# A change to a kernel

A Trainium2 kernel in Tile. Each change is traced through the code before it is run; then its result is given, and at the end why.

## The inputs

From the reference program:

~~~python
D_MODEL = 1024
BATCH = 1
SEQ = 512
DEPTH = 2
POOL_WINDOWS = (2, 4, 8, 16)
POOL_GROUP = 128
POOL_WIDTH = POOL_GROUP * len(POOL_WINDOWS)
ATTN_HEADS = 8
HEAD_DIM = 64
ATTN_WIDTH = ATTN_HEADS * HEAD_DIM
MOBA_BLOCK = 256
MOBA_TOPK = 3
Q_CHUNK = 64
RNN_BLOCKS = 10
RNN_BLOCK = 128
RNN_WIDTH = RNN_BLOCKS * RNN_BLOCK
RNN_CONV = 4
RG_C = 8.0
D_FF = 2816
FFN_CONV = 3
EPS = 1e-6
NEG_INF = -1e30
N_EVEN = (DEPTH + 1) // 2
N_ODD = DEPTH // 2
kernel_name = "hybrid_pool_moba_rglru_convffn"
_drawn_inputs = setup_inputs
def setup_inputs(seed: int = 0) -> dict:
    key = jax.random.key(seed)
    ks = jax.random.split(key, 24)
    f32 = jnp.float32
    nrm = lambda k, shape, s: jax.random.normal(k, shape, f32) * s
    u = jax.random.uniform(ks[16], (N_ODD, RNN_WIDTH), f32, minval=0.9, maxval=0.999)
    a0 = u ** (1.0 / RG_C)
    return {
        "x": nrm(ks[0], (BATCH, SEQ, D_MODEL), 1.0),
        "norm_mix": 1.0 + nrm(ks[1], (DEPTH, D_MODEL), 0.05),
        "norm_ffn": 1.0 + nrm(ks[2], (DEPTH, D_MODEL), 0.05),
        "pa_w_in": nrm(ks[3], (N_EVEN, D_MODEL, POOL_WIDTH + 3 * ATTN_WIDTH), D_MODEL ** -0.5),
        "pa_pool_w": nrm(ks[4], (N_EVEN, len(POOL_WINDOWS), POOL_GROUP, POOL_GROUP), POOL_GROUP ** -0.5),
        "pa_pool_scale": 1.0 + nrm(ks[5], (N_EVEN, POOL_WIDTH), 0.1),
        "pa_q_gain": 1.0 + nrm(ks[6], (N_EVEN, HEAD_DIM), 0.05),
        "pa_k_gain": 1.0 + nrm(ks[7], (N_EVEN, HEAD_DIM), 0.05),
        "pa_w_out": nrm(ks[8], (N_EVEN, POOL_WIDTH + ATTN_WIDTH, D_MODEL), (POOL_WIDTH + ATTN_WIDTH) ** -0.5),
        "rg_w_in": nrm(ks[9], (N_ODD, D_MODEL, 2 * RNN_WIDTH), D_MODEL ** -0.5),
        "rg_conv_w": nrm(ks[10], (N_ODD, RNN_CONV, RNN_WIDTH), RNN_CONV ** -0.5),
        "rg_conv_b": nrm(ks[11], (N_ODD, RNN_WIDTH), 0.01),
        "rg_w_a": nrm(ks[12], (N_ODD, RNN_BLOCKS, RNN_BLOCK, RNN_BLOCK), RNN_BLOCK ** -0.5),
        "rg_b_a": nrm(ks[13], (N_ODD, RNN_WIDTH), 0.01),
        "rg_w_x": nrm(ks[14], (N_ODD, RNN_BLOCKS, RNN_BLOCK, RNN_BLOCK), RNN_BLOCK ** -0.5),
        "rg_b_x": nrm(ks[15], (N_ODD, RNN_WIDTH), 0.01),
        "rg_lambda": jnp.log(a0) - jnp.log1p(-a0),
        "rg_w_out": nrm(ks[17], (N_ODD, RNN_WIDTH, D_MODEL), RNN_WIDTH ** -0.5),
        "ffn_w_in": nrm(ks[18], (DEPTH, D_MODEL, 2 * D_FF), D_MODEL ** -0.5),
        "ffn_conv_w": nrm(ks[19], (DEPTH, FFN_CONV, 2 * D_FF), FFN_CONV ** -0.5),
        "ffn_conv_b": nrm(ks[20], (DEPTH, 2 * D_FF), 0.01),
        "ffn_w_out": nrm(ks[21], (DEPTH, D_FF, D_MODEL), D_FF ** -0.5),
    }
def setup_inputs(seed=0):
    import zlib
    import numpy as np
    out = dict(_drawn_inputs(seed))
    spreads = {}
    factors = {'pa_q_gain': 5.427,
     'pa_k_gain': 5.878,
     'rg_b_a': 64.0,
     'rg_b_x': 57.636,
     'ffn_conv_b': 5.215,
     'rg_conv_b': 2.929}
    for name, (base, spread) in spreads.items():
        noise = np.random.default_rng([zlib.crc32(name.encode()), seed]).standard_normal(out[name].shape)
        drawn = base * np.exp(spread * noise) if base else spread * noise
        out[name] = __import__('jax').numpy.asarray(drawn.astype(out[name].dtype))
    for name, factor in factors.items():
        out[name] = (out[name] * factor).astype(out[name].dtype)
    return out
~~~

## The kernel

This version passes the check below.

~~~python
from contextlib import ExitStack
import numpy as np
import concourse.bass as bass
import concourse.tile as tile
from concourse import mybir
from concourse._compat import with_exitstack
from concourse.masks import make_identity
F32 = mybir.dt.float32
F32R = mybir.dt.float32r
AF = mybir.ActivationFunctionType
ALU = mybir.AluOpType
AX = mybir.AxisListType
P = 128
S = 512
D = 1024
KD = D // P
EPS = 1e-6
NB = S // P
H = 8
DH = 64
NPAIR = H // 2
WINDOWS = (2, 4, 8, 16)
PADW = 16
RB = 10
FF = 2816
NF = FF // P
BIG = 1e30
PC = {}
_n = 0
for _name, _w in (("nm0", 8), ("nf0", 8), ("nm1", 8), ("nf1", 8), ("ps", 4), ("qg", 1), ("kg", 1),
                  ("rcw", 40), ("rcb", 10), ("ba", 10), ("bx", 10), ("lam", 10)):
    PC[_name] = _n
    _n += _w
NPA = _n
@with_exitstack
def tile_trunk(ctx: ExitStack, tc: tile.TileContext, xT, par, fpar, w_v, w_q, w_k, w_u, w_pool, w_po, w_ao,
               f0_in, f0_out, r_in, r_ax, r_out, f1_in, f1_out, out):
    nc = tc.nc
    cst = ctx.enter_context(tc.tile_pool(name="cst", bufs=1))
    wp = ctx.enter_context(tc.tile_pool(name="wp", bufs=3))
    xp = ctx.enter_context(tc.tile_pool(name="xp", bufs=1))
    sm = ctx.enter_context(tc.tile_pool(name="sm", bufs=4))
    pp = ctx.enter_context(tc.tile_pool(name="pp", bufs=4, space=bass.MemoryType.PSUM))
    cur = {}
    def T(tag, dt=F32):
        return cur["tp"].tile([P, S], dt, name=tag, tag=tag, bufs=cur["bufs"][tag])
    def phase(name, **bufs):
        if cur:
            cur["cm"].__exit__(None, None, None)
        cur["cm"] = tc.tile_pool(name=name, bufs=1)
        cur["tp"] = cur["cm"].__enter__()
        cur["bufs"] = bufs
    def N(name, bufs):
        return xp.tile([P, S], F32, name=name, tag=name, bufs=bufs)
    def XG(name, dt=F32R):
        return xp.tile([P, S], dt, name=name, tag=name, bufs=1)
    def MM(name):
        return pp.tile([P, S], F32, name=name, tag="mm", bufs=4)
    def AT(name):
        return pp.tile([P, S], F32, name=name, tag="at", bufs=4)
    def f(t):
        return t.bitcast(F32)
    prm = cst.tile([P, NPA], F32, name="prm")
    nc.sync.dma_start(prm, par)
    def pc(name, i=0):
        c = PC[name] + i
        return prm[:, c:c + 1]
    X = [cst.tile([P, S], F32, name=f"x{d}") for d in range(KD)]
    ident = cst.tile([P, P], F32, name="ident")
    make_identity(nc, ident)
    ones = cst.tile([P, 1], F32, name="ones")
    nc.vector.memset(ones, 1.0)
    epst = cst.tile([P, 1], F32, name="epst")
    nc.vector.memset(epst, EPS)
    fprm = cst.tile([P, 2 * 2 * NF * 4], F32, name="fprm")
    def wload(src, n):
        raw = wp.tile([P, 1024], F32, name="wraw", bufs=4)[:, :n]
        nc.sync.dma_start(raw, src)
        hi = wp.tile([P, 1024], F32R, name="whi", bufs=3)[:, :n]
        lo = wp.tile([P, 1024], F32R, name="wlo", bufs=3)[:, :n]
        nc.scalar.copy(hi, raw)
        nc.vector.tensor_sub(lo, raw, f(hi))
        return hi, lo
    def mm3(ps, sh, sl, mh, ml, start, stop):
        nc.tensor.matmul(ps, lhsT=sh, rhs=mh, start=start, stop=False, skip_group_check=True)
        nc.tensor.matmul(ps, lhsT=sh, rhs=ml, start=False, stop=False, skip_group_check=True)
        nc.tensor.matmul(ps, lhsT=sl, rhs=mh, start=False, stop=stop, skip_group_check=True)
    def split_of(src, scale, hi, lo):
        if scale is None:
            nc.scalar.copy(hi, src)
            nc.vector.tensor_sub(lo, src, f(hi))
        else:
            nc.scalar.activation(hi, src, AF.Copy, scale=scale)
            nc.vector.scalar_tensor_tensor(lo, src, scale, f(hi), op0=ALU.mult, op1=ALU.subtract)
        return hi, lo
    class Norm:
        def __init__(self, gain):
            self.gain = gain
            self.xh, self.xl = {}, {}
            self.ss = None
        def tile_done(self, d):
            hi = XG(f"xh{d}")
            lo = XG(f"xl{d}")
            g = pc(self.gain, d)
            nc.scalar.activation(hi, X[d], AF.Copy, scale=g)
            nc.vector.scalar_tensor_tensor(lo, X[d], g, f(hi), op0=ALU.mult, op1=ALU.subtract)
            self.xh[d], self.xl[d] = hi, lo
            if self.ss is None:
                self.ss = N("ss", 1)
                nc.scalar.activation(self.ss, X[d], AF.Square)
            else:
                sq = N("sq", 3)
                nc.scalar.activation(sq, X[d], AF.Square)
                nc.gpsimd.tensor_tensor(self.ss, self.ss, sq, op=ALU.add)
        def finish(self, bc=True):
            st = AT("st")
            for b in range(NB):
                nc.tensor.matmul(st[:, b:b + 1], lhsT=self.ss[:, b * P:(b + 1) * P], rhs=ones, start=True, stop=True)
            sd = sm.tile([P, NB], F32, name="sd")
            nc.scalar.activation(sd, st[:, :NB], AF.Sqrt, scale=1.0 / D, bias=epst)
            self.r = sm.tile([P, NB], F32, name="rt")
            nc.vector.reciprocal(self.r, sd)
            ps = AT("bc")
            for b in range(NB):
                nc.tensor.transpose(ps[:, b * P:(b + 1) * P], self.r[:, b:b + 1].to_broadcast([P, P]), ident)
            self.bc = N("rbc", 1)
            nc.scalar.copy(self.bc, ps)
    def up_tile(norm, src, name):
        wh, wl = wload(src, 1024)
        ps = MM(name)
        for k in range(KD):
            c = slice(k * P, (k + 1) * P)
            mm3(ps, wh[:, c], wl[:, c], norm.xh[k], norm.xl[k], k == 0, k == KD - 1)
        return ps
    def down(src_chunks, yh, yl, after):
        nk = len(yh)
        for d in range(KD):
            ps = MM("dn")
            k = 0
            for src, n in src_chunks(d):
                wh, wl = wload(src, n * P)
                for i in range(n):
                    c = slice(i * P, (i + 1) * P)
                    mm3(ps, wh[:, c], wl[:, c], yh[k], yl[k], k == 0, k == nk - 1)
                    k += 1
            nc.vector.tensor_tensor(X[d], ps, X[d], op=ALU.add)
            after(d)
    phase("mix0", v=8, qka=18, hn=5, dist=1, bias=2, lg=4, pm=2)
    n0 = Norm("nm0")
    def tok_proj(src, get):
        ps = [get(f"tk{b}") for b in range(NB)]
        for k2 in range(KD // 2):
            if src is w_v:
                for d in (2 * k2, 2 * k2 + 1):
                    nc.sync.dma_start(X[d], xT[d * P:(d + 1) * P, :])
                    n0.tile_done(d)
            wh, wl = wload(src[k2], 1024)
            for kk in range(2):
                k = 2 * k2 + kk
                c = slice(kk * S, (kk + 1) * S)
                for b in range(NB):
                    t = slice(b * P, (b + 1) * P)
                    mm3(ps[b], n0.xh[k][:, t], n0.xl[k][:, t], wh[:, c], wl[:, c], k == 0, k == KD - 1)
        return ps
    vps = tok_proj(w_v, MM)
    n0.finish()
    VH, VL = [], []
    for b in range(NB):
        hi, lo = split_of(vps[b], n0.r[:, b:b + 1], T("v", F32R), T("v", F32R))
        VH.append(hi)
        VL.append(lo)
    dist = T("dist")
    nc.gpsimd.iota(dist, pattern=[[-1, S]], base=S - P, channel_multiplier=1, allow_small_or_imprecise_dtypes=True)
    def heads(src, get, g):
        ps = tok_proj(src, get)
        nrm = []
        for b in range(NB):
            r = n0.r[:, b:b + 1]
            sq = T("lg")
            nc.scalar.activation(sq, ps[b], AF.Square, scale=r)
            s8 = sm.tile([P, H], F32, name="s8")
            nc.vector.tensor_reduce(s8, sq.rearrange("p (h c) -> p h c", h=H), axis=AX.X, op=ALU.add)
            sd = sm.tile([P, H], F32, name="sd8")
            nc.scalar.activation(sd, s8, AF.Sqrt, scale=1.0 / DH, bias=epst)
            ri = sm.tile([P, H], F32, name="ri8")
            nc.vector.reciprocal(ri, sd)
            rr = sm.tile([P, H], F32, name="rr8")
            nc.vector.tensor_scalar(rr, ri, r, None, op0=ALU.mult)
            t = T("hn")
            nc.vector.tensor_tensor(t.rearrange("p (h c) -> p h c", h=H), ps[b].rearrange("p (h c) -> p h c", h=H),
                                    rr[:, :, None].to_broadcast([P, H, DH]), op=ALU.mult)
            nrm.append(t)
        hi, lo = [], []
        for hp in range(NPAIR):
            tp_ = AT("tp")
            for b in range(NB):
                nc.tensor.transpose(tp_[:, b * P:(b + 1) * P], nrm[b][:, hp * P:(hp + 1) * P], ident)
            a, b_ = split_of(tp_, g, T("qka", F32R), T("qka", F32R))
            hi.append(a)
            lo.append(b_)
        return hi, lo
    qg8 = cst.tile([P, 1], F32, name="qg8")
    nc.vector.tensor_scalar(qg8, pc("qg"), -(DH ** -0.5), None, op0=ALU.mult)
    QH, QL = heads(w_q, AT, qg8)
    KH, KL = heads(w_k, MM, pc("kg"))
    AH, AL = [], []
    for hp in range(NPAIR):
        ah, al = T("qka", F32R), T("qka", F32R)
        for s in range(2):
            h = 2 * hp + s
            rows = slice(s * DH, (s + 1) * DH)
            slope = 2.0 ** (-8.0 * (h + 1) / H)
            bias = T("bias")
            nc.gpsimd.tensor_scalar(bias, dist, slope, None, op0=ALU.mult)
            nc.gpsimd.affine_select(bias, bias, pattern=[[-1, S]], compare_op=ALU.is_ge, fill=BIG, base=S - P,
                                    channel_multiplier=1)
            av = AT("av")
            for b in range(NB):
                if b % 2 == 0:
                    ph = cur["tp"].tile([P, NB, 2 * P], F32R, name="pth", tag="pth", bufs=2)
                    pl = cur["tp"].tile([P, NB, 2 * P], F32R, name="ptl", tag="ptl", bufs=2)
                o = slice((b % 2) * P, (b % 2 + 1) * P)
                w = (b + 1) * P
                t = slice(b * P, w)
                sp = AT("s")
                mm3(sp[:, :w], QH[hp][rows, t], QL[hp][rows, t], KH[hp][rows, :w], KL[hp][rows, :w], True, True)
                lg = T("lg")
                mn = sm.tile([P, 1], F32, name="mn")
                nc.vector.tensor_tensor_reduce(lg[:, :w], sp[:, :w], bias[:, S - w:], 1.0, 3e38, op0=ALU.add,
                                               op1=ALU.min, accum_out=mn)
                su = sm.tile([P, 1], F32, name="su")
                nc.scalar.activation(lg[:, :w], lg[:, :w], AF.Exp, scale=-1.0, bias=mn, accum_out=su)
                ri = sm.tile([P, 1], F32, name="ri")
                nc.vector.reciprocal(ri, su)
                nc.vector.tensor_scalar(lg[:, :w], lg[:, :w], ri, None, op0=ALU.mult)
                tr = AT("tr")
                for kb in range(b + 1):
                    c = slice(kb * P, (kb + 1) * P)
                    nc.tensor.transpose(tr[:, c], lg[:, c], ident)
                trv = tr[:, :w].rearrange("p (k q) -> p k q", q=P)
                nc.scalar.copy(ph[:, :b + 1, o], trv)
                nc.vector.tensor_sub(pl[:, :b + 1, o], trv, f(ph[:, :b + 1, o]))
                if b % 2:
                    c = slice(hp * P, (hp + 1) * P)
                    for kb in range(b + 1):
                        o = P if kb == b else 0
                        mm3(av[:, (b - 1) * P + o:w], VH[kb][:, c], VL[kb][:, c], ph[:, kb, o:], pl[:, kb, o:],
                            kb == 0, kb == b)
            nc.scalar.copy(ah[rows, :], av[rows, :])
            nc.vector.tensor_sub(al[rows, :], av[rows, :], f(ah[rows, :]))
        AH.append(ah)
        AL.append(al)
    cinv = cst.tile([P, PADW], F32, name="cinv")
    nc.gpsimd.iota(cinv, pattern=[[1, PADW]], base=1, channel_multiplier=0, allow_small_or_imprecise_dtypes=True)
    nc.vector.reciprocal(cinv, cinv)
    ub = [cur["tp"].tile([P, PADW + S], F32, name=f"ub{i}") for i in range(3)]
    for u in ub:
        nc.gpsimd.memset(u[:, :PADW], 0.0)
    pwh, pwl = None, None
    PH, PL = [], []
    M = []
    for g, win in enumerate(WINDOWS):
        ps = up_tile(n0, w_u[g], "u")
        u = ub[0]
        nc.vector.tensor_tensor(u[:, PADW:], ps, n0.bc, op=ALU.mult)
        src = u
        step = 1
        i = 0
        while step < win:
            dst = ub[1 + i % 2]
            nc.gpsimd.tensor_tensor(dst[:, PADW:], src[:, PADW:], src[:, PADW - step:PADW + S - step], op=ALU.add)
            src = dst
            step *= 2
            i += 1
        m = T("hn")
        nc.vector.scalar_tensor_tensor(m, src[:, PADW:], 1.0 / win, u[:, PADW:], op0=ALU.mult, op1=ALU.subtract)
        e = sm.tile([P, PADW], F32, name="edge")
        nc.vector.tensor_tensor(e[:, :win], src[:, PADW:PADW + win], cinv[:, :win], op=ALU.mult)
        nc.vector.tensor_tensor(m[:, :win], e[:, :win], u[:, PADW:PADW + win], op=ALU.subtract)
        M.append(m)
    pwh, pwl = wload(w_pool, 4 * P)
    for g in range(4):
        pps = MM("pp")
        c = slice(g * P, (g + 1) * P)
        mh, ml = split_of(M[g], None, T("pm", F32R), T("pm", F32R))
        mm3(pps, pwh[:, c], pwl[:, c], mh, ml, True, True)
        hi, lo = split_of(pps, pc("ps", g), XG(f"xh{g}"), XG(f"xl{g}"))
        PH.append(hi)
        PL.append(lo)
    for d2 in range(KD // 2):
        wh, wl = wload(w_po[d2], 1024)
        for dd in range(2):
            d = 2 * d2 + dd
            ps = MM("po")
            for k in range(4):
                c = slice((dd * 4 + k) * P, (dd * 4 + k + 1) * P)
                mm3(ps, wh[:, c], wl[:, c], PH[k], PL[k], k == 0, k == 3)
            nc.vector.tensor_tensor(X[d], ps, X[d], op=ALU.add)
    nc.sync.dma_start(fprm, fpar)
    nf = Norm("nf0")
    for d2 in range(KD // 2):
        wh, wl = wload(w_ao[d2], 1024)
        for dd in range(2):
            d = 2 * d2 + dd
            ps = MM("ao")
            for k in range(4):
                c = slice((dd * 4 + k) * P, (dd * 4 + k + 1) * P)
                mm3(ps, wh[:, c], wl[:, c], AH[k], AL[k], k == 0, k == 3)
            nc.vector.tensor_tensor(X[d], ps, X[d], op=ALU.add)
            nf.tile_done(d)
    nf.finish()
    def ffn(layer, norm, w_in, w_out, after):
        def conv(m):
            c0 = (layer * 2 * NF + m) * 4
            cw = [fprm[:, c0 + i:c0 + i + 1] for i in range(4)]
            ps = up_tile(norm, w_in[m], "up")
            z = T("z")
            nc.vector.tensor_tensor(z, ps, norm.bc, op=ALU.mult)
            a = T("a")
            nc.scalar.activation(a, z, AF.Identity, scale=cw[2], bias=cw[3])
            for sh, w in ((1, cw[1]), (2, cw[0])):
                nc.vector.scalar_tensor_tensor(a[:, sh:], z[:, :S - sh], w, a[:, sh:], op0=ALU.mult, op1=ALU.add)
            return a
        for h0 in range(2):
            half(layer, norm, w_in, w_out[h0], h0 * NF // 2, conv, after if h0 else (lambda d: None))
    def half(layer, norm, w_in, w_out, j0, conv, after):
        yh, yl = [], []
        for j in range(j0, j0 + NF // 2):
            g = conv(NF + j)
            gg = T("gg")
            nc.scalar.activation(gg, g, AF.Gelu_apprx_tanh)
            u = conv(j)
            y = T("y")
            nc.vector.tensor_tensor(y, u, gg, op=ALU.mult)
            hi, lo = split_of(y, None, T("yy", F32R), T("yy", F32R))
            yh.append(hi)
            yl.append(lo)
        def chunks(d):
            return [(w_out[d][:, o * P:(o + n) * P], n) for o, n in ((0, 6), (6, 5))]
        down(chunks, yh, yl, after)
    phase("ffn0", z=4, a=4, gg=2, y=2, yy=30)
    n1 = Norm("nm1")
    ffn(0, nf, f0_in, f0_out, n1.tile_done)
    n1.finish()
    phase("mix1", z=3, a=2, xrs=4, r=6, i=2, bb=5, h=10, yy=20)
    lam = prm[:, PC["lam"]:PC["lam"] + RB]
    sc = [cst.tile([P, RB], F32, name=f"sc{i}") for i in range(5)]
    nc.scalar.activation(sc[0], lam, AF.Abs)
    nc.scalar.activation(sc[0], sc[0], AF.Exp, scale=-1.0)
    nc.vector.tensor_scalar(sc[1], sc[0], 2.0, None, op0=ALU.add)
    nc.vector.reciprocal(sc[1], sc[1])
    nc.vector.tensor_tensor(sc[1], sc[0], sc[1], op=ALU.mult)
    nc.vector.tensor_tensor(sc[2], sc[1], sc[1], op=ALU.mult)
    nc.vector.memset(sc[3], 1.0 / 17.0)
    for n in range(7, -1, -1):
        nc.vector.tensor_tensor(sc[3], sc[3], sc[2], op=ALU.mult)
        nc.vector.tensor_scalar(sc[3], sc[3], 1.0 / (2 * n + 1), None, op0=ALU.add)
    nc.vector.tensor_tensor(sc[3], sc[3], sc[1], op=ALU.mult)
    nc.vector.tensor_scalar(sc[4], lam, -1.0, 0.0, op0=ALU.mult, op1=ALU.max)
    nc.vector.scalar_tensor_tensor(sc[4], sc[3], 2.0, sc[4], op0=ALU.mult, op1=ALU.add)
    c8 = cst.tile([P, RB], F32, name="c8")
    c4 = cst.tile([P, RB], F32, name="c4")
    nc.vector.tensor_scalar(c8, sc[4], -8.0, None, op0=ALU.mult)
    nc.vector.tensor_scalar(c4, sc[4], 4.0, None, op0=ALU.mult)
    HS = []
    order = mybir.DependencyInfo(mybir.DependencyClass.NoSync, mybir.DependencyReason.DATA)
    def behind(ins, prev):
        tc.add_manual_dep(ins.ins, prev.ins.name, order, reason="one table set at a time")
    GRP = 5
    for g0 in range(0, RB, GRP):
        R, BB = [], []
        last = None
        for n in range(g0, g0 + GRP):
            ps = up_tile(n1, r_in[RB + n], "xr")
            z = T("z")
            nc.vector.tensor_tensor(z, ps, n1.bc, op=ALU.mult)
            cw = [pc("rcw", 4 * n + i) for i in range(4)]
            a = T("a")
            nc.scalar.activation(a, z, AF.Identity, scale=cw[3], bias=pc("rcb", n))
            for sh in range(1, 4):
                nc.vector.scalar_tensor_tensor(a[:, sh:], z[:, :S - sh], cw[3 - sh], a[:, sh:], op0=ALU.mult,
                                               op1=ALU.add)
            xh, xl = split_of(a, None, T("xrs", F32R), T("xrs", F32R))
            if n % 2 == 0:
                gwh, gwl = wload(r_ax[n // 2], 4 * P)
            gt = []
            for s in range(2):
                c = slice((2 * (n % 2) + s) * P, (2 * (n % 2) + s + 1) * P)
                gp = AT("gp")
                mm3(gp, gwh[:, c], gwl[:, c], xh, xl, True, True)
                o = T("r" if s == 0 else "i")
                last = nc.scalar.activation(o, gp, AF.Sigmoid, bias=pc("ba" if s == 0 else "bx", n))
                gt.append(o)
            bb = T("bb")
            nc.vector.tensor_tensor(bb, gt[1], a, op=ALU.mult)
            R.append(gt[0])
            BB.append(bb)
        TA, A = [], []
        for i in range(GRP):
            t = T("h")
            ins = nc.scalar.activation(t, R[i], AF.Tanh, scale=c4[:, g0 + i:g0 + i + 1])
            behind(ins, last)
            TA.append(t)
            last2 = ins
        for i in range(GRP):
            ins = nc.scalar.activation(R[i], R[i], AF.Exp, scale=c8[:, g0 + i:g0 + i + 1])
            behind(ins, last2)
            A.append(R[i])
            last3 = ins
        for i in range(GRP):
            h = TA[i]
            ins = nc.scalar.activation(h, h, AF.Sqrt)
            behind(ins, last3)
            nc.vector.scalar_tensor_tensor(h, A[i], 1.0, h, op0=ALU.add, op1=ALU.mult)
            nc.vector.tensor_tensor(h, h, BB[i], op=ALU.mult)
            nc.vector.tensor_tensor_scan(h, A[i], h, 0.0, op0=ALU.mult, op1=ALU.add)
            HS.append(h)
    yh, yl = [], []
    for n in range(RB):
        ps = up_tile(n1, r_in[n], "gt")
        z = T("z")
        nc.vector.tensor_tensor(z, ps, n1.bc, op=ALU.mult)
        nc.scalar.activation(z, z, AF.Gelu_apprx_tanh)
        nc.vector.tensor_tensor(z, HS[n], z, op=ALU.mult)
        hi, lo = split_of(z, None, T("yy", F32R), T("yy", F32R))
        yh.append(hi)
        yl.append(lo)
    nf1 = Norm("nf1")
    down(lambda d: [(r_out[d][:, o * P:(o + 5) * P], 5) for o in (0, 5)], yh, yl, nf1.tile_done)
    nf1.finish()
    phase("ffn1", z=4, a=4, gg=2, y=2, yy=30)
    def store(d):
        nc.sync.dma_start(out[d * P:(d + 1) * P, :], X[d])
    ffn(1, nf1, f1_in, f1_out, store)
    cur["cm"].__exit__(None, None, None)
def _lhs(w, mt):
    k, m = w.shape[0] // P, mt
    return np.ascontiguousarray(w.reshape(k, P, m, P).transpose(2, 1, 0, 3).reshape(m, P, k * P))
def _rows(w):
    k = w.shape[0] // P
    n = w.shape[1]
    return np.ascontiguousarray(w.reshape(k // 2, 2, P, n).transpose(0, 2, 1, 3).reshape(k // 2, P, 2 * n))
def _two(w):
    return np.stack([_lhs(w[:FF // 2], KD), _lhs(w[FF // 2:], KD)])
def _half(w):
    t = w.reshape(4, P, 4, 2, P).transpose(2, 1, 3, 0, 4)
    return np.ascontiguousarray(t.reshape(4, P, 8 * P))
def _col(v):
    return v.reshape(-1, P).T
def _layout(i):
    a = {k: np.asarray(v) for k, v in i.items()}
    par = np.concatenate(
        [_col(a["norm_mix"][0]), _col(a["norm_ffn"][0]), _col(a["norm_mix"][1]), _col(a["norm_ffn"][1]),
         _col(a["pa_pool_scale"][0]),
         np.concatenate([a["pa_q_gain"][0], a["pa_q_gain"][0]])[:, None],
         np.concatenate([a["pa_k_gain"][0], a["pa_k_gain"][0]])[:, None],
         a["rg_conv_w"][0].reshape(4, RB, P).transpose(2, 1, 0).reshape(P, 40),
         _col(a["rg_conv_b"][0]), _col(a["rg_b_a"][0]), _col(a["rg_b_x"][0]), _col(a["rg_lambda"][0])], axis=1)
    fp = []
    for l in range(2):
        cw = a["ffn_conv_w"][l].reshape(3, 2 * NF, P)
        cb = a["ffn_conv_b"][l].reshape(1, 2 * NF, P)
        fp.append(np.concatenate([cw, cb], axis=0).transpose(2, 1, 0).reshape(P, 2 * NF * 4))
    win = a["pa_w_in"][0]
    wout = a["pa_w_out"][0]
    rax = np.stack([a["rg_w_a"][0], a["rg_w_x"][0]], axis=1)
    rax = rax.reshape(RB // 2, 4, P, P).transpose(0, 2, 1, 3).reshape(RB // 2, P, 4 * P)
    arrays = [
        a["x"][0].T, par, np.concatenate(fp, axis=1),
        _rows(win[:, 1536:2048]), _rows(win[:, 512:1024]), _rows(win[:, 1024:1536]), _lhs(win[:, :512], 4),
        a["pa_pool_w"][0].transpose(1, 0, 2).reshape(P, 4 * P), _half(wout[:512]), _half(wout[512:]),
        _lhs(a["ffn_w_in"][0], 2 * NF), _two(a["ffn_w_out"][0]),
        _lhs(a["rg_w_in"][0], 2 * RB), rax, _lhs(a["rg_w_out"][0], KD),
        _lhs(a["ffn_w_in"][1], 2 * NF), _two(a["ffn_w_out"][1]),
    ]
    return [np.ascontiguousarray(t) for t in arrays]
def kernel(**inputs):
    import concourse.bacc as _bacc
    from concourse.bass_utils import run_bass_kernel_spmd as _run
    nc = _bacc.Bacc("TRN2", target_bir_lowering=False, num_devices=1)
    arrays, args = {}, []
    for n, t in enumerate(_layout(inputs)):
        arrays[f"in_{n}_dram"] = t
        args.append(nc.dram_tensor(f"in_{n}_dram", t.shape, mybir.dt.from_np(t.dtype), kind="ExternalInput").ap())
    args.append(nc.dram_tensor("out_0_dram", (D, S), F32, kind="ExternalOutput").ap())
    with tile.TileContext(nc) as tc:
        tile_trunk(tc, *args)
    r = _run(nc, [arrays], core_ids=[0])
    return np.ascontiguousarray(r.results[0]["out_0_dram"].T).reshape(1, S, D)
~~~

## The check

Each version is built for the chip and then run in the instruction-level simulator with its race detector on. The run must end, and the outputs must be finite and agree with the reference within bounds. A version can fail by a data race, a semaphore race, a deadlock, NaN or inf, wrong values, a read of memory that it has not written, or a refusal by the build. The simulator fills memory that was never written with NaN and refuses most reads of bytes that still belong to an earlier tile. Tile gives a tile its slot at its first write; tiles of one tag take their slots in the order in which the code first writes them, while other ready work may be reordered; a deadlock over slots is found when the kernel is built.

## Change 1, to the kernel above

~~~diff
--- before.py
+++ after.py
@@ -32,6 +32,10 @@
     PC[_name] = _n
     _n += _w
 NPA = _n
+GRP = 5
+RG_ORDER = [("x", 0), ("x", 1), ("g", 0), ("x", 2), ("x", 3), ("g", 1), ("x", 4), ("x", 5), ("g", 2), ("x", 6), ("x", 7),
+            ("g", 3), ("x", 8), ("x", 9)] + [("g", n) for n in range(4, RB)]
+RAW, WB, AHEAD = 3, 4, 2
 @with_exitstack
 def tile_trunk(ctx: ExitStack, tc: tile.TileContext, xT, par, fpar, w_v, w_q, w_k, w_u, w_pool, w_po, w_ao,
                f0_in, f0_out, r_in, r_ax, r_out, f1_in, f1_out, out):
@@ -40,12 +44,11 @@
     wp = ctx.enter_context(tc.tile_pool(name="wp", bufs=3))
     xp = ctx.enter_context(tc.tile_pool(name="xp", bufs=1))
     sm = ctx.enter_context(tc.tile_pool(name="sm", bufs=4))
-    pp = ctx.enter_context(tc.tile_pool(name="pp", bufs=4, space=bass.MemoryType.PSUM))
     cur = {}
     def T(tag, dt=F32):
         return cur["tp"].tile([P, S], dt, name=tag, tag=tag, bufs=cur["bufs"][tag])
     def phase(name, **bufs):
-        if cur:
+        if "cm" in cur:
             cur["cm"].__exit__(None, None, None)
         cur["cm"] = tc.tile_pool(name=name, bufs=1)
         cur["tp"] = cur["cm"].__enter__()
@@ -54,10 +57,16 @@
         return xp.tile([P, S], F32, name=name, tag=name, bufs=bufs)
     def XG(name, dt=F32R):
         return xp.tile([P, S], dt, name=name, tag=name, bufs=1)
+    def PS(name, tag):
+        return cur["pp"].tile([P, S], F32, name=name, tag=tag, bufs=cur["banks"][tag])
     def MM(name):
-        return pp.tile([P, S], F32, name=name, tag="mm", bufs=4)
-    def AT(name):
-        return pp.tile([P, S], F32, name=name, tag="at", bufs=4)
+        return PS(name, "mm")
+    def psum(name, **banks):
+        if "pp" in cur:
+            cur["pm"].__exit__(None, None, None)
+        cur["pm"] = tc.tile_pool(name=name, bufs=1, space=bass.MemoryType.PSUM)
+        cur["pp"] = cur["pm"].__enter__()
+        cur["banks"] = banks
     def f(t):
         return t.bitcast(F32)
     prm = cst.tile([P, NPA], F32, name="prm")
@@ -66,6 +75,8 @@
         c = PC[name] + i
         return prm[:, c:c + 1]
     X = [cst.tile([P, S], F32, name=f"x{d}") for d in range(KD)]
+    for d in range(KD):
+        nc.sync.dma_start(X[d], xT[d * P:(d + 1) * P, :])
     ident = cst.tile([P, P], F32, name="ident")
     make_identity(nc, ident)
     ones = cst.tile([P, 1], F32, name="ones")
@@ -73,13 +84,49 @@
     epst = cst.tile([P, 1], F32, name="epst")
     nc.vector.memset(epst, EPS)
     fprm = cst.tile([P, 2 * 2 * NF * 4], F32, name="fprm")
-    def wload(src, n):
-        raw = wp.tile([P, 1024], F32, name="wraw", bufs=4)[:, :n]
+    chunks = []
+    for src in (w_q, w_k, w_v, w_u):
+        chunks += [(src[i], 1024) for i in range(4)]
+    chunks.append((w_pool, 4 * P))
+    for src in (w_po, w_ao):
+        chunks += [(src[i], 1024) for i in range(4)]
+    def ffn_chunks(w_in, w_out):
+        for h in range(2):
+            for j in range(h * NF // 2, (h + 1) * NF // 2):
+                chunks.extend([(w_in[NF + j], 1024), (w_in[j], 1024)])
+            for d in range(KD):
+                chunks.extend([(w_out[h][d][:, :6 * P], 6 * P), (w_out[h][d][:, 6 * P:], 5 * P)])
+    ffn_chunks(f0_in, f0_out)
+    for kind, n in RG_ORDER:
+        if kind == "x":
+            chunks.append((r_in[RB + n], 1024))
+            if n % 2 == 0:
+                chunks.append((r_ax[n // 2], 4 * P))
+        else:
+            chunks.append((r_in[n], 1024))
+    for d in range(KD):
+        chunks.extend([(r_out[d][:, :5 * P], 5 * P), (r_out[d][:, 5 * P:], 5 * P)])
+    ffn_chunks(f1_in, f1_out)
+    ready = []
+    used = [0]
+    def convert():
+        src, n = chunks[len(ready)]
+        raw = wp.tile([P, 1024], F32, name="wraw", bufs=RAW)[:, :n]
         nc.sync.dma_start(raw, src)
-        hi = wp.tile([P, 1024], F32R, name="whi", bufs=3)[:, :n]
-        lo = wp.tile([P, 1024], F32R, name="wlo", bufs=3)[:, :n]
-        nc.scalar.copy(hi, raw)
-        nc.vector.tensor_sub(lo, raw, f(hi))
+        hi = wp.tile([P, 1024], F32R, name="whi", bufs=WB)[:, :n]
+        lo = wp.tile([P, 1024], F32R, name="wlo", bufs=WB)[:, :n]
+        parts = 2 if len(ready) < 2 else 1
+        for i in range(parts):
+            c = slice(i * n // parts, (i + 1) * n // parts)
+            nc.scalar.copy(hi[:, c], raw[:, c])
+            nc.vector.tensor_sub(lo[:, c], raw[:, c], f(hi[:, c]))
+        ready.append((hi, lo, n))
+    def wnext(n, ahead=AHEAD):
+        while len(ready) < min(used[0] + 1 + ahead, len(chunks)):
+            convert()
+        hi, lo, got = ready[used[0]]
+        assert got == n
+        used[0] += 1
         return hi, lo
     def mm3(ps, sh, sl, mh, ml, start, stop):
         nc.tensor.matmul(ps, lhsT=sh, rhs=mh, start=start, stop=False, skip_group_check=True)
@@ -99,46 +146,45 @@
             self.xh, self.xl = {}, {}
             self.ss = None
         def tile_done(self, d):
-            hi = XG(f"xh{d}")
-            lo = XG(f"xl{d}")
-            g = pc(self.gain, d)
-            nc.scalar.activation(hi, X[d], AF.Copy, scale=g)
-            nc.vector.scalar_tensor_tensor(lo, X[d], g, f(hi), op0=ALU.mult, op1=ALU.subtract)
-            self.xh[d], self.xl[d] = hi, lo
+            self.split(d)
+            self.square(d)
+        def split(self, d):
+            self.xh[d], self.xl[d] = split_of(X[d], pc(self.gain, d), XG(f"xh{d}"), XG(f"xl{d}"))
+        def square(self, d):
             if self.ss is None:
                 self.ss = N("ss", 1)
                 nc.scalar.activation(self.ss, X[d], AF.Square)
             else:
-                sq = N("sq", 3)
+                sq = N("sq", 2)
                 nc.scalar.activation(sq, X[d], AF.Square)
                 nc.gpsimd.tensor_tensor(self.ss, self.ss, sq, op=ALU.add)
-        def finish(self, bc=True):
-            st = AT("st")
+        def finish(self, tag):
+            st = PS("st", tag)
             for b in range(NB):
                 nc.tensor.matmul(st[:, b:b + 1], lhsT=self.ss[:, b * P:(b + 1) * P], rhs=ones, start=True, stop=True)
             sd = sm.tile([P, NB], F32, name="sd")
             nc.scalar.activation(sd, st[:, :NB], AF.Sqrt, scale=1.0 / D, bias=epst)
             self.r = sm.tile([P, NB], F32, name="rt")
             nc.vector.reciprocal(self.r, sd)
-            ps = AT("bc")
+            ps = PS("bc", tag)
             for b in range(NB):
                 nc.tensor.transpose(ps[:, b * P:(b + 1) * P], self.r[:, b:b + 1].to_broadcast([P, P]), ident)
             self.bc = N("rbc", 1)
             nc.scalar.copy(self.bc, ps)
-    def up_tile(norm, src, name):
-        wh, wl = wload(src, 1024)
+    def up_tile(norm, name):
+        wh, wl = wnext(1024)
         ps = MM(name)
         for k in range(KD):
             c = slice(k * P, (k + 1) * P)
             mm3(ps, wh[:, c], wl[:, c], norm.xh[k], norm.xl[k], k == 0, k == KD - 1)
         return ps
-    def down(src_chunks, yh, yl, after):
+    def down(parts, yh, yl, after):
         nk = len(yh)
         for d in range(KD):
             ps = MM("dn")
             k = 0
-            for src, n in src_chunks(d):
-                wh, wl = wload(src, n * P)
+            for n in parts:
+                wh, wl = wnext(n * P)
                 for i in range(n):
                     c = slice(i * P, (i + 1) * P)
                     mm3(ps, wh[:, c], wl[:, c], yh[k], yl[k], k == 0, k == nk - 1)
@@ -146,15 +192,15 @@
             nc.vector.tensor_tensor(X[d], ps, X[d], op=ALU.add)
             after(d)
     phase("mix0", v=8, qka=18, hn=5, dist=1, bias=2, lg=4, pm=2)
+    psum("ps0", mm=3, s=2, tr=2, av=1)
     n0 = Norm("nm0")
-    def tok_proj(src, get):
-        ps = [get(f"tk{b}") for b in range(NB)]
+    def tok_proj(tags, first=False):
+        ps = [PS(f"tk{b}", t) for b, t in enumerate(tags)]
         for k2 in range(KD // 2):
-            if src is w_v:
+            if first:
                 for d in (2 * k2, 2 * k2 + 1):
-                    nc.sync.dma_start(X[d], xT[d * P:(d + 1) * P, :])
-                    n0.tile_done(d)
-            wh, wl = wload(src[k2], 1024)
+                    n0.split(d)
+            wh, wl = wnext(1024, 1 if first else AHEAD)
             for kk in range(2):
                 k = 2 * k2 + kk
                 c = slice(kk * S, (kk + 1) * S)
@@ -162,17 +208,11 @@
                     t = slice(b * P, (b + 1) * P)
                     mm3(ps[b], n0.xh[k][:, t], n0.xl[k][:, t], wh[:, c], wl[:, c], k == 0, k == KD - 1)
         return ps
-    vps = tok_proj(w_v, MM)
-    n0.finish()
-    VH, VL = [], []
-    for b in range(NB):
-        hi, lo = split_of(vps[b], n0.r[:, b:b + 1], T("v", F32R), T("v", F32R))
-        VH.append(hi)
-        VL.append(lo)
     dist = T("dist")
     nc.gpsimd.iota(dist, pattern=[[-1, S]], base=S - P, channel_multiplier=1, allow_small_or_imprecise_dtypes=True)
-    def heads(src, get, g):
-        ps = tok_proj(src, get)
+    qg8 = cst.tile([P, 1], F32, name="qg8")
+    nc.vector.tensor_scalar(qg8, pc("qg"), -(DH ** -0.5), None, op0=ALU.mult)
+    def normed(ps):
         nrm = []
         for b in range(NB):
             r = n0.r[:, b:b + 1]
@@ -190,19 +230,32 @@
             nc.vector.tensor_tensor(t.rearrange("p (h c) -> p h c", h=H), ps[b].rearrange("p (h c) -> p h c", h=H),
                                     rr[:, :, None].to_broadcast([P, H, DH]), op=ALU.mult)
             nrm.append(t)
+        return nrm
+    def headed(nrm, g):
         hi, lo = [], []
         for hp in range(NPAIR):
-            tp_ = AT("tp")
+            tps = PS("tp", "tr")
             for b in range(NB):
-                nc.tensor.transpose(tp_[:, b * P:(b + 1) * P], nrm[b][:, hp * P:(hp + 1) * P], ident)
-            a, b_ = split_of(tp_, g, T("qka", F32R), T("qka", F32R))
+                nc.tensor.transpose(tps[:, b * P:(b + 1) * P], nrm[b][:, hp * P:(hp + 1) * P], ident)
+            a, b_ = split_of(tps, g, T("qka", F32R), T("qka", F32R))
             hi.append(a)
             lo.append(b_)
         return hi, lo
-    qg8 = cst.tile([P, 1], F32, name="qg8")
-    nc.vector.tensor_scalar(qg8, pc("qg"), -(DH ** -0.5), None, op0=ALU.mult)
-    QH, QL = heads(w_q, AT, qg8)
-    KH, KL = heads(w_k, MM, pc("kg"))
+    qps = tok_proj(("mm", "mm", "mm", "av"), True)
+    for d in range(KD):
+        n0.square(d)
+    n0.finish("tr")
+    qn = normed(qps)
+    kps = tok_proj(("s", "s", "tr", "tr"))
+    QH, QL = headed(qn, qg8)
+    kn = normed(kps)
+    vps = tok_proj(("mm", "mm", "mm", "av"))
+    KH, KL = headed(kn, pc("kg"))
+    VH, VL = [], []
+    for b in range(NB):
+        hi, lo = split_of(vps[b], n0.r[:, b:b + 1], T("v", F32R), T("v", F32R))
+        VH.append(hi)
+        VL.append(lo)
     AH, AL = [], []
     for hp in range(NPAIR):
         ah, al = T("qka", F32R), T("qka", F32R)
@@ -214,7 +267,7 @@
             nc.gpsimd.tensor_scalar(bias, dist, slope, None, op0=ALU.mult)
             nc.gpsimd.affine_select(bias, bias, pattern=[[-1, S]], compare_op=ALU.is_ge, fill=BIG, base=S - P,
                                     channel_multiplier=1)
-            av = AT("av")
+            av = PS("av", "av")
             for b in range(NB):
                 if b % 2 == 0:
                     ph = cur["tp"].tile([P, NB, 2 * P], F32R, name="pth", tag="pth", bufs=2)
@@ -222,7 +275,7 @@
                 o = slice((b % 2) * P, (b % 2 + 1) * P)
                 w = (b + 1) * P
                 t = slice(b * P, w)
-                sp = AT("s")
+                sp = PS("s", "s")
                 mm3(sp[:, :w], QH[hp][rows, t], QL[hp][rows, t], KH[hp][rows, :w], KL[hp][rows, :w], True, True)
                 lg = T("lg")
                 mn = sm.tile([P, 1], F32, name="mn")
@@ -233,7 +286,7 @@
                 ri = sm.tile([P, 1], F32, name="ri")
                 nc.vector.reciprocal(ri, su)
                 nc.vector.tensor_scalar(lg[:, :w], lg[:, :w], ri, None, op0=ALU.mult)
-                tr = AT("tr")
+                tr = PS("tr", "tr")
                 for kb in range(b + 1):
                     c = slice(kb * P, (kb + 1) * P)
                     nc.tensor.transpose(tr[:, c], lg[:, c], ident)
@@ -260,7 +313,7 @@
     PH, PL = [], []
     M = []
     for g, win in enumerate(WINDOWS):
-        ps = up_tile(n0, w_u[g], "u")
+        ps = up_tile(n0, "u")
         u = ub[0]
         nc.vector.tensor_tensor(u[:, PADW:], ps, n0.bc, op=ALU.mult)
         src = u
@@ -278,7 +331,7 @@
         nc.vector.tensor_tensor(e[:, :win], src[:, PADW:PADW + win], cinv[:, :win], op=ALU.mult)
         nc.vector.tensor_tensor(m[:, :win], e[:, :win], u[:, PADW:PADW + win], op=ALU.subtract)
         M.append(m)
-    pwh, pwl = wload(w_pool, 4 * P)
+    pwh, pwl = wnext(4 * P)
     for g in range(4):
         pps = MM("pp")
         c = slice(g * P, (g + 1) * P)
@@ -288,7 +341,7 @@
         PH.append(hi)
         PL.append(lo)
     for d2 in range(KD // 2):
-        wh, wl = wload(w_po[d2], 1024)
+        wh, wl = wnext(1024)
         for dd in range(2):
             d = 2 * d2 + dd
             ps = MM("po")
@@ -299,7 +352,7 @@
     nc.sync.dma_start(fprm, fpar)
     nf = Norm("nf0")
     for d2 in range(KD // 2):
-        wh, wl = wload(w_ao[d2], 1024)
+        wh, wl = wnext(1024)
         for dd in range(2):
             d = 2 * d2 + dd
             ps = MM("ao")
@@ -308,12 +361,13 @@
                 mm3(ps, wh[:, c], wl[:, c], AH[k], AL[k], k == 0, k == 3)
             nc.vector.tensor_tensor(X[d], ps, X[d], op=ALU.add)
             nf.tile_done(d)
-    nf.finish()
-    def ffn(layer, norm, w_in, w_out, after):
+    psum("ps1", mm=6, at=2)
+    nf.finish("at")
+    def ffn(layer, norm, after):
         def conv(m):
             c0 = (layer * 2 * NF + m) * 4
             cw = [fprm[:, c0 + i:c0 + i + 1] for i in range(4)]
-            ps = up_tile(norm, w_in[m], "up")
+            ps = up_tile(norm, "up")
             z = T("z")
             nc.vector.tensor_tensor(z, ps, norm.bc, op=ALU.mult)
             a = T("a")
@@ -322,8 +376,8 @@
                 nc.vector.scalar_tensor_tensor(a[:, sh:], z[:, :S - sh], w, a[:, sh:], op0=ALU.mult, op1=ALU.add)
             return a
         for h0 in range(2):
-            half(layer, norm, w_in, w_out[h0], h0 * NF // 2, conv, after if h0 else (lambda d: None))
-    def half(layer, norm, w_in, w_out, j0, conv, after):
+            half(h0 * NF // 2, conv, after if h0 else (lambda d: None))
+    def half(j0, conv, after):
         yh, yl = [], []
         for j in range(j0, j0 + NF // 2):
             g = conv(NF + j)
@@ -335,14 +389,12 @@
             hi, lo = split_of(y, None, T("yy", F32R), T("yy", F32R))
             yh.append(hi)
             yl.append(lo)
-        def chunks(d):
-            return [(w_out[d][:, o * P:(o + n) * P], n) for o, n in ((0, 6), (6, 5))]
-        down(chunks, yh, yl, after)
+        down((6, 5), yh, yl, after)
     phase("ffn0", z=4, a=4, gg=2, y=2, yy=30)
     n1 = Norm("nm1")
-    ffn(0, nf, f0_in, f0_out, n1.tile_done)
-    n1.finish()
-    phase("mix1", z=3, a=2, xrs=4, r=6, i=2, bb=5, h=10, yy=20)
+    ffn(0, nf, n1.tile_done)
+    n1.finish("at")
+    phase("mix1", z=2, a=2, xrs=4, i=2, h=10, gz=8, yy=20)
     lam = prm[:, PC["lam"]:PC["lam"] + RB]
     sc = [cst.tile([P, RB], F32, name=f"sc{i}") for i in range(5)]
     nc.scalar.activation(sc[0], lam, AF.Abs)
@@ -362,77 +414,88 @@
     c4 = cst.tile([P, RB], F32, name="c4")
     nc.vector.tensor_scalar(c8, sc[4], -8.0, None, op0=ALU.mult)
     nc.vector.tensor_scalar(c4, sc[4], 4.0, None, op0=ALU.mult)
-    HS = []
     order = mybir.DependencyInfo(mybir.DependencyClass.NoSync, mybir.DependencyReason.DATA)
     def behind(ins, prev):
-        tc.add_manual_dep(ins.ins, prev.ins.name, order, reason="one table set at a time")
-    GRP = 5
-    for g0 in range(0, RB, GRP):
-        R, BB = [], []
-        last = None
-        for n in range(g0, g0 + GRP):
-            ps = up_tile(n1, r_in[RB + n], "xr")
-            z = T("z")
-            nc.vector.tensor_tensor(z, ps, n1.bc, op=ALU.mult)
-            cw = [pc("rcw", 4 * n + i) for i in range(4)]
-            a = T("a")
-            nc.scalar.activation(a, z, AF.Identity, scale=cw[3], bias=pc("rcb", n))
-            for sh in range(1, 4):
-                nc.vector.scalar_tensor_tensor(a[:, sh:], z[:, :S - sh], cw[3 - sh], a[:, sh:], op0=ALU.mult,
-                                               op1=ALU.add)
-            xh, xl = split_of(a, None, T("xrs", F32R), T("xrs", F32R))
-            if n % 2 == 0:
-                gwh, gwl = wload(r_ax[n // 2], 4 * P)
-            gt = []
-            for s in range(2):
-                c = slice((2 * (n % 2) + s) * P, (2 * (n % 2) + s + 1) * P)
-                gp = AT("gp")
-                mm3(gp, gwh[:, c], gwl[:, c], xh, xl, True, True)
-                o = T("r" if s == 0 else "i")
-                last = nc.scalar.activation(o, gp, AF.Sigmoid, bias=pc("ba" if s == 0 else "bx", n))
-                gt.append(o)
-            bb = T("bb")
-            nc.vector.tensor_tensor(bb, gt[1], a, op=ALU.mult)
-            R.append(gt[0])
-            BB.append(bb)
-        TA, A = [], []
-        for i in range(GRP):
-            t = T("h")
-            ins = nc.scalar.activation(t, R[i], AF.Tanh, scale=c4[:, g0 + i:g0 + i + 1])
-            behind(ins, last)
-            TA.append(t)
-            last2 = ins
-        for i in range(GRP):
-            ins = nc.scalar.activation(R[i], R[i], AF.Exp, scale=c8[:, g0 + i:g0 + i + 1])
-            behind(ins, last2)
-            A.append(R[i])
-            last3 = ins
-        for i in range(GRP):
-            h = TA[i]
-            ins = nc.scalar.activation(h, h, AF.Sqrt)
-            behind(ins, last3)
-            nc.vector.scalar_tensor_tensor(h, A[i], 1.0, h, op0=ALU.add, op1=ALU.mult)
-            nc.vector.tensor_tensor(h, h, BB[i], op=ALU.mult)
-            nc.vector.tensor_tensor_scan(h, A[i], h, 0.0, op0=ALU.mult, op1=ALU.add)
-            HS.append(h)
-    yh, yl = [], []
-    for n in range(RB):
-        ps = up_tile(n1, r_in[n], "gt")
+        if prev is not None:
+            tc.add_manual_dep(ins.ins, prev.ins.name, order, reason="one table set at a time")
+        return ins
+    HS, GZ, R, BB = {}, {}, {}, {}
+    last = [None]
+    pend = []
+    def flush():
+        ins = last[0]
+        prev = ins
+        for n in pend:
+            HS[n] = T("h")
+            ins = behind(nc.scalar.activation(HS[n], R[n], AF.Tanh, scale=c4[:, n:n + 1]), prev)
+        prev = ins
+        for n in pend:
+            ins = behind(nc.scalar.activation(R[n], R[n], AF.Exp, scale=c8[:, n:n + 1]), prev)
+        prev = ins
+        for n in pend:
+            h = HS[n]
+            ins = behind(nc.scalar.activation(h, h, AF.Sqrt), prev)
+            nc.vector.scalar_tensor_tensor(h, R[n], 1.0, h, op0=ALU.add, op1=ALU.mult)
+            nc.vector.tensor_tensor(h, h, BB[n], op=ALU.mult)
+            nc.vector.tensor_tensor_scan(h, R[n], h, 0.0, op0=ALU.mult, op1=ALU.add)
+        last[0] = ins
+        pend.clear()
+    def gate_up(n):
+        ps = up_tile(n1, "gt")
+        GZ[n] = T("gz")
+        nc.vector.tensor_tensor(GZ[n], ps, n1.bc, op=ALU.mult)
+    yh, yl = [None] * RB, [None] * RB
+    def gate_out(n):
+        z = GZ[n]
+        behind(nc.scalar.activation(z, z, AF.Gelu_apprx_tanh), last[0])
+        nc.vector.tensor_tensor(z, HS[n], z, op=ALU.mult)
+        yh[n], yl[n] = split_of(z, None, T("yy", F32R), T("yy", F32R))
+    flushed = False
+    for kind, n in RG_ORDER:
+        if kind == "g":
+            gate_up(n)
+            if flushed:
+                gate_out(n)
+            continue
+        ps = up_tile(n1, "xr")
         z = T("z")
         nc.vector.tensor_tensor(z, ps, n1.bc, op=ALU.mult)
-        nc.scalar.activation(z, z, AF.Gelu_apprx_tanh)
-        nc.vector.tensor_tensor(z, HS[n], z, op=ALU.mult)
-        hi, lo = split_of(z, None, T("yy", F32R), T("yy", F32R))
-        yh.append(hi)
-        yl.append(lo)
+        cw = [pc("rcw", 4 * n + i) for i in range(4)]
+        a = T("a")
+        nc.scalar.activation(a, z, AF.Identity, scale=cw[3], bias=pc("rcb", n))
+        for sh in range(1, 4):
+            nc.vector.scalar_tensor_tensor(a[:, sh:], z[:, :S - sh], cw[3 - sh], a[:, sh:], op0=ALU.mult, op1=ALU.add)
+        xh, xl = split_of(a, None, T("xrs", F32R), T("xrs", F32R))
+        if n % 2 == 0:
+            gwh, gwl = wnext(4 * P)
+        gt = []
+        prev = last[0]
+        for s in range(2):
+            c = slice((2 * (n % 2) + s) * P, (2 * (n % 2) + s + 1) * P)
+            gp = PS("gp", "at")
+            mm3(gp, gwh[:, c], gwl[:, c], xh, xl, True, True)
+            o = T("yy" if s == 0 else "i")
+            last[0] = behind(nc.scalar.activation(o, gp, AF.Sigmoid, bias=pc("ba" if s == 0 else "bx", n)), prev)
+            gt.append(o)
+        R[n] = gt[0]
+        BB[n] = T("yy")
+        nc.vector.tensor_tensor(BB[n], gt[1], a, op=ALU.mult)
+        pend.append(n)
+        if len(pend) == GRP:
+            flush()
+        if n == RB - 1:
+            flushed = True
+            for g in sorted(GZ):
+                gate_out(g)
     nf1 = Norm("nf1")
-    down(lambda d: [(r_out[d][:, o * P:(o + 5) * P], 5) for o in (0, 5)], yh, yl, nf1.tile_done)
-    nf1.finish()
+    down((5, 5), yh, yl, nf1.tile_done)
+    nf1.finish("at")
     phase("ffn1", z=4, a=4, gg=2, y=2, yy=30)
     def store(d):
         nc.sync.dma_start(out[d * P:(d + 1) * P, :], X[d])
-    ffn(1, nf1, f1_in, f1_out, store)
+    ffn(1, nf1, store)
     cur["cm"].__exit__(None, None, None)
+    cur["pm"].__exit__(None, None, None)
 def _lhs(w, mt):
     k, m = w.shape[0] // P, mt
     return np.ascontiguousarray(w.reshape(k, P, m, P).transpose(2, 1, 0, 3).reshape(m, P, k * P))
~~~

### Trace

1. Hunks, in order.
- Constants: `GRP`, `RG_ORDER`, `RAW, WB, AHEAD = 3, 4, 2`.
- The fixed PSUM pool (mm=4, at=4) goes. `PS(name, tag)` and `psum(...)` open PSUM pools per stage.
- X loads move ahead of everything.
- `wload` becomes a `chunks` list with `convert` and `wnext`. Tags: wraw 4 to 3, whi and wlo 3 to 4.
- `Norm`: `tile_done` splits into `split` and `square`; sq 3 to 2; `finish(tag)`.
- `up_tile` and `down` take weights from `wnext`.
- mix0: `psum("ps0", mm=3, s=2, tr=2, av=1)`. `heads` becomes `normed` plus `headed`, and projection order becomes q, k, v.
- Attention tags become s, tr, av.
- `psum("ps1", mm=6, at=2)` precedes `nf.finish("at")`.
- mix1: tags z=2, a=2, xrs=4, i=2, h=10, gz=8, yy=20, with `flush`, `gate_up`, `gate_out`.
- The final line closes the PSUM pool.

2. Space first, in bytes per partition. wp: (3+4+4) x 4096 = 45056. xp: 16 xh/xl tiles, ss 1, sq 2, rbc 1, so 20 x 2048 = 40960. mix0: 40 tiles x 2048 = 81920, pth and ptl 4 x 4096 = 16384, ub 3 x 2112 = 6336, giving 104640. cst: prm 512, X 16384, ident 512, ones and epst 64, fprm 1408, qg8 32, cinv 64, sc 320, c8 and c4 128, giving 19424. sm: nine small tags x 4 x 32 = 1152, plus edge 256, giving 1408. Total 211488. The Trainium skill's SBUF page leaves about 208 KiB, so about 1,300 bytes remain. Space is not refused.

3. PSUM banks: 3+2+2+1 = 8 and 6+2 = 8. Each [128, 512] fp32 tile is 2 KiB, one bank. Both pools fit exactly.

4. Does the chunk order match consumption? Calls run q, k, v, then four `up_tile(n0, "u")`, then `wnext(4 * P)`, po, ao: the list has w_q, w_k, w_v, w_u, w_pool, w_po, w_ao. In ffn, `conv(NF + j)` then `conv(j)` meets `[(w_in[NF + j], 1024), (w_in[j], 1024)]`, and `down((6, 5), ...)` meets 6P and 5P. mix1 walks the same `RG_ORDER`, with r_ax after even x. Orders agree.

5. Can a weight slot be demanded while its holder has later readers? Using chunk u converts up to u+2. The longest hold is gwh: x0 is u, r_ax[0] is u+1, x1 is u+2. `wnext` for x1 converts to u+4, and u+4 takes u's slot. Live chunks are then u+1 to u+4, four against WB = 4. In the middle, x4 and x5 give the same count, since g1 lies before x4. The last pair x8, x9 is identical. The raw ring frees after each conversion. No cycle here.

6. First projection: `qps = tok_proj(("mm", "mm", "mm", "av"), True)`. Four tiles take three mm banks and the av bank, all empty. X is loaded before `n0.split(d)`; tile dependencies order the DMA. The squares follow, then `n0.finish("tr")`: st takes one tr bank and bc the other. st is released after the Sqrt read, bc after `nc.scalar.copy(self.bc, ps)`. n0.r is written before `normed` reads it.

7. `qn = normed(qps)`. Each trip allocates lg (four slots, read by the reduce and then freed) and `t = T("hn")`. After four trips qn[0] to qn[3] hold four hn slots of five. Their only readers are the transposes in `headed(qn, qg8)`, and every pair hp reads all four. qps banks are released by the multiplies into qn.

8. `kps = tok_proj(("s", "s", "tr", "tr"))`. kps[0] and kps[1] take both s banks; kps[2] and kps[3] take both tr banks once st and bc are released. The matmuls can run. The readers of kps[2] are, inside `normed(kps)`, the Square and the `nc.vector.tensor_tensor(t.rearrange(...), ps[b].rearrange(...), ...)` that writes kn[2]. The same holds for kps[3] and kn[3].

9. Next in the code comes `QH, QL = headed(qn, qg8)`, before `kn = normed(kps)`. Its first line per pair is `tps = PS("tp", "tr")`. Tile tag order for tr is st, bc, kps[2], kps[3], tp0, tp1, tp2, tp3. The first transpose into tp0 needs a tr bank, and both belong to kps[2] and kps[3]. Can other ready work free one? Only the writes of kn[2] or kn[3] can.

10. The hn order is qn0, qn1, qn2, qn3, kn0, kn1, kn2, kn3, with hn=5 in `phase("mix0", v=8, qka=18, hn=5, ...)`. kn0 may take the fifth slot even if moved earlier. kn1 needs a qn slot. qn0 is released only after its transpose in the fourth pair, into tp3, and the other qn tiles likewise. So kn1 waits on tp0 to tp3, tp0 waits on kps[2] or kps[3], and those wait on kn2 or kn3, which come after kn1 in tag order. The cycle is closed.

11. Could slack elsewhere break it? kn0 releases only kps[0], an s bank, useless to a tr tile. mm and av banks carry other tags. qka has 18 slots and does not bind. Reordering ready work cannot help because neither side of the cycle has a ready instruction. Vector and Scalar issue order is therefore not even the deciding matter; the slot counts are.

12. The remaining slots, briefly. `vps` takes mm x3 and av after qn's multiplies, fine by itself; VH splits free them before the attention av. In mix1, yy=20 holds R and BB for ten blocks. gate_out(0) needs two more; R[0] and BB[0] have their last reads in the first flush, which is emitted earlier. Four gz tiles are written in the code ahead of the last flush against eight slots, and h has ten for ten.

13. In `flush`, `prev` is taken before each loop, so Tanh follows the last Sigmoid, Exp the last Tanh and Sqrt the last Exp. The Sigmoids of the next group sit behind `last[0]`. Manual edges point backward only, so they form no cycle among themselves. `behind` returns `ins`, so `last[0]` is an instruction. In-place `activation(h, h, AF.Sqrt)` is unchanged.

14. Weighing: one fault is certain on every schedule, a slot cycle between the two tr banks held by kps[2], kps[3] and the five hn slots, four held by qn. It is met early in mix0, while the build assigns slots, before any simulation. Space totals stay below the limit, and no other place traced comes first. The forecast is that the build reports a deadlock over tile slots.

Verdict before the run: it deadlocks (chance of passing: 3 in 100).

### Result

The version deadlocked.

~~~text
DeadlockException: Deadlock detected!
Tile bias_952 (needed by I-953, InstTensorScalarPtr from kernel.py::267) is waiting for a slot of tag 'bias' (without tag= or offset=, a tile's tag is its name) of pool 'mix0' (bufs=2); all of that tag's slots are held by bias_750, bias_850.
Tile tp_488 (needed by I-489, InstMatmult from kernel.py::239) is waiting for a slot of tag 'tr' of pool 'ps0' (bufs=2); all of that tag's slots are held by tk2_360, tk3_361.
Tile hn_546 (needed by I-547, InstTensorTensor from kernel.py::230) is waiting for a slot of tag 'hn' (without tag= or offset=, a tile's tag is its name) of pool 'mix0' (bufs=5); all of that tag's slots are held by hn_320, hn_332, hn_344, hn_356, hn_534.
Tile whi_1813 (needed by I-1815, InstTensorCopy from kernel.py::121) is waiting for a slot of tag 'whi' (without tag= or offset=, a tile's tag is its name) of pool 'wp' (bufs=4); all of that tag's slots are held by whi_1644, whi_1684, whi_1725, whi_1779.
Tile wraw_1914 (needed by I-1915, InstDMACopy from kernel.py::115) is waiting for a slot of tag 'wraw' (without tag= or offset=, a tile's tag is its name) of pool 'wp' (bufs=3); all of that tag's slots are held by wraw_1811, wraw_1845, wraw_1879.
If the tiles on a line above must be live at the same time, raise bufs= for their tag or give some of them another tag.
  line 549, in kernel: with tile.TileContext(nc) as tc:
~~~

## Trying a fix

Steps 9 and 10 found it: tp_488 is the first query transpose, tk2_360 and tk3_361 are kps[2] and kps[3], and hn_546 is kn1 behind four qn tiles and kn0. The query transposes need banks outside tr; the mm banks, freed by normed(qps), serve.

~~~diff
--- before.py
+++ after.py
@@ -232,8 +232,8 @@
             nrm.append(t)
         return nrm
-    def headed(nrm, g):
+    def headed(nrm, g, tag):
         hi, lo = [], []
         for hp in range(NPAIR):
-            tps = PS("tp", "tr")
+            tps = PS("tp", tag)
             for b in range(NB):
                 nc.tensor.transpose(tps[:, b * P:(b + 1) * P], nrm[b][:, hp * P:(hp + 1) * P], ident)
@@ -248,8 +248,8 @@
     qn = normed(qps)
     kps = tok_proj(("s", "s", "tr", "tr"))
-    QH, QL = headed(qn, qg8)
+    QH, QL = headed(qn, qg8, "mm")
     kn = normed(kps)
     vps = tok_proj(("mm", "mm", "mm", "av"))
-    KH, KL = headed(kn, pc("kg"))
+    KH, KL = headed(kn, pc("kg"), "tr")
     VH, VL = [], []
     for b in range(NB):
~~~

For their banks the query transposes now wait only for qn's reads of qps and for earlier query splits, so all qn slots can free without kn1. vps reuses mm after the query splits; key transposes use tr after kn has read kps. No slot or byte is added, and code order now meets every slot count traced. The remaining risk is a race or wrong value in the reworked stages that the deadlock hid. Chance of passing: 88 in 100.

The patched version passed the check.

The passing run confirms that the build finds no slot cycle and that the stages behind it, mix1 included, keep the check's bounds; the patched version was not run on a chip. The patch cures the fault for the check, with no slot added. Change 1's order of projections stays. It gives up some freedom: the first three `vps` tiles now also wait for the query splits to leave the `mm` banks.

## Why change 1 failed

The deciding rule, that a tile waits while all its tag's slots are held, comes from the message; the counts come from the code. The kernel before change 1 had `hn=5` too, but its `heads` placed the Q transposes ahead of the K projection in the code. The K tiles therefore wrote into `hn` only behind reads that nothing of K could block, and the transposes drew on the four `at` banks while K's projection used `mm`.

On a chip. The build stops while the instructions are being ordered, so no program exists and nothing reaches a chip.

The trace in hindsight. The forecast was right, and steps 9 and 10 decided it. The message bears out step 10's "kn0 may take the fifth slot". One number is off: step 2 charges "prm 512", but `NPA` is 118, so prm is 472 bytes, 480 with the 32-byte rounding used for the small tiles; the total falls by 32 to 211456 and its conclusion stands. Step 1 also overstates "X loads move ahead of everything": `nc.sync.dma_start(prm, par)` still comes before them, which has no bearing on the cycle. The space and weight-ring counts of steps 2 and 5, and steps 12 and 13 on mix1, are borne out as far as the patched version's passing run goes. No second fault showed.

To carry over. When a change delays the readers of one set of tiles past a step that claims slots of a tag those readers need, list who holds each slot of both tags and which instruction frees it. Here two `tr` banks and five `hn` slots closed a cycle that each tag alone would not show.
